# A change to a kernel

A Trainium2 kernel in Tile. Each change is traced through the code before it is run; then its result is given, and at the end why.

## The inputs

From the reference program:

~~~python
D_MODEL = 2048
BATCH = 1
SEQ = 512
DEPTH = 1
PLE_DIM = 256
A_HEADS = 16
A_KV_GROUPS = 4
A_REP = A_HEADS // A_KV_GROUPS
HEAD_DIM = 64
A_WIDTH = A_HEADS * HEAD_DIM
A_KV_WIDTH = A_KV_GROUPS * HEAD_DIM
CMP_LEN = 32
CMP_STRIDE = 16
CMP_RATIO = CMP_LEN // CMP_STRIDE
SEL_BLOCK = 64
SEL_TOP_N = 16
WINDOW = 512
Q_BLOCK = 128
FORCE_BONUS = 1000.0
B_WIDTH = D_MODEL // 2
B_GROUPS = 8
B_GROUP_DIM = B_WIDTH // B_GROUPS
B_CHUNK = 128
N_BRANCHES = 2
NEG = -1e30
EPS = 1e-6
IN_SPLITS = [A_WIDTH,
             6 * A_KV_WIDTH,
             3 * A_HEADS,
             A_WIDTH,
             2 * B_WIDTH,
             B_WIDTH,
             N_BRANCHES * D_MODEL]
IN_WIDTH = int(sum(IN_SPLITS))
SPLIT_IDX = [int(c) for c in np.cumsum(IN_SPLITS)[:-1]]
kernel_name = "hybrid_nsa_gmlp_gated_block"
_drawn_inputs = setup_inputs
def setup_inputs(seed: int = 0) -> dict:
    key = jax.random.key(seed)
    ks = jax.random.split(key, 24)
    f32 = jnp.float32
    nrm = lambda k, shape, sc: jax.random.normal(k, shape, f32) * sc
    L = DEPTH
    return {
        "x": nrm(ks[0], (BATCH, SEQ, D_MODEL), 1.0),
        "p": nrm(ks[1], (DEPTH, BATCH, SEQ, PLE_DIM), 1.0),
        "norm_g": 1.0 + nrm(ks[2], (L, D_MODEL), 0.05),
        "w_in": nrm(ks[3], (L, D_MODEL, IN_WIDTH), D_MODEL ** -0.5),
        "cmp_pe_k": nrm(ks[4], (L, CMP_LEN, HEAD_DIM), 0.1),
        "cmp_w1_k": nrm(ks[5], (L, CMP_LEN, HEAD_DIM, HEAD_DIM), (CMP_LEN * HEAD_DIM) ** -0.5),
        "cmp_w2_k": nrm(ks[6], (L, HEAD_DIM, HEAD_DIM), HEAD_DIM ** -0.5),
        "cmp_pe_v": nrm(ks[7], (L, CMP_LEN, HEAD_DIM), 0.1),
        "cmp_w1_v": nrm(ks[8], (L, CMP_LEN, HEAD_DIM, HEAD_DIM), (CMP_LEN * HEAD_DIM) ** -0.5),
        "cmp_w2_v": nrm(ks[9], (L, HEAD_DIM, HEAD_DIM), HEAD_DIM ** -0.5),
        "ln_v_g": 1.0 + nrm(ks[10], (L, B_WIDTH), 0.05),
        "ln_v_b": nrm(ks[11], (L, B_WIDTH), 0.02),
        "sgu_w": nrm(ks[12], (L, B_GROUPS, B_CHUNK, B_CHUNK), B_CHUNK ** -0.5),
        "sgu_b": 1.0 + nrm(ks[13], (L, B_GROUPS, B_CHUNK), 0.05),
        "w_up_a": nrm(ks[14], (L, A_WIDTH, D_MODEL), A_WIDTH ** -0.5),
        "w_up_b": nrm(ks[15], (L, B_WIDTH, D_MODEL), B_WIDTH ** -0.5),
        "w_out": nrm(ks[16], (L, D_MODEL, D_MODEL), D_MODEL ** -0.5),
        "w_ple": nrm(ks[17], (L, PLE_DIM, D_MODEL), PLE_DIM ** -0.5),
        "w_ple_gate": nrm(ks[18], (L, D_MODEL, D_MODEL), D_MODEL ** -0.5),
        "final_g": 1.0 + nrm(ks[19], (D_MODEL,), 0.05),
    }
def setup_inputs(seed=0):
    import zlib
    import numpy as np
    out = dict(_drawn_inputs(seed))
    spreads = {}
    factors = {'norm_g': 2.693,
     'cmp_pe_k': 8.0,
     'cmp_w1_k': 4.451,
     'cmp_w2_k': 4.421,
     'cmp_pe_v': 21.044,
     'ln_v_g': 8.0,
     'ln_v_b': 33.621,
     'sgu_b': 6.026}
    for name, (base, spread) in spreads.items():
        noise = np.random.default_rng([zlib.crc32(name.encode()), seed]).standard_normal(out[name].shape)
        drawn = base * np.exp(spread * noise) if base else spread * noise
        out[name] = __import__('jax').numpy.asarray(drawn.astype(out[name].dtype))
    for name, factor in factors.items():
        out[name] = (out[name] * factor).astype(out[name].dtype)
    return out
~~~

## The kernel

This version passes the check below.

~~~python
import math
from collections import deque
from contextlib import ExitStack
import numpy as np
import concourse.bass as bass
import concourse.tile as tile
from concourse import mybir
from concourse._compat import with_exitstack
from concourse.masks import make_identity
F32 = mybir.dt.float32
F32R = mybir.dt.float32r
BF16 = mybir.dt.bfloat16
AF = mybir.ActivationFunctionType
ALU = mybir.AluOpType
AX = mybir.AxisListType
PSUM = bass.MemoryType.PSUM
P = 128
S = 512
D = 2048
TT = S // P
KT = D // P
HEADS = 16
GROUPS = 4
HD = 64
NCMP = 32
EPS = 1e-6
MASKED = -3.0e32
C_Q, C_KV, C_G, C_ZA, C_UV, C_ZB, C_M = 0, 1024, 2560, 2608, 3632, 5680, 6704
SLOPE = [float(v) for v in np.power(
    np.float32(2.0), -8.0 * np.arange(1, HEADS + 1, dtype=np.float32) / HEADS).astype(np.float32)]
class Job:
    def __init__(self, name, kind, w, c0, cols, kt, act, evac, banks=None, tail=0):
        self.name, self.kind, self.w, self.c0, self.cols, self.kt = name, kind, w, c0, cols, kt
        self.act, self.evac, self.banks, self.tail = act, evac, banks, tail
        self.per_sub = max(1, 512 // cols)
        self.per_load = 2 * self.per_sub
@with_exitstack
def kernel_body(ctx: ExitStack, tc: tile.TileContext, x, p, norm_g, w_in,
                      pe_k, w1_k, w2_k, pe_v, w1_v, w2_v, ln_g, ln_b, sgu_w, sgu_b,
                      w_up_a, w_up_b, w_out, w_ple, w_ple_gate, final_g, out):
    nc = tc.nc
    x, out = x[0], out[0]
    p = p[0, 0]
    norm_g, w_in, ln_g, ln_b, sgu_w, sgu_b = norm_g[0], w_in[0], ln_g[0], ln_b[0], sgu_w[0], sgu_b[0]
    pe_k, w1_k, w2_k, pe_v, w1_v, w2_v = pe_k[0], w1_k[0], w2_k[0], pe_v[0], w1_v[0], w2_v[0]
    w_up_a, w_up_b, w_out, w_ple, w_ple_gate = w_up_a[0], w_up_b[0], w_out[0], w_ple[0], w_ple_gate[0]
    ctx.enter_context(tc.manual_schedule())
    const = ctx.enter_context(tc.tile_pool(name="const", bufs=1))
    stream = ctx.enter_context(tc.tile_pool(name="stream", bufs=3))
    acts = ctx.enter_context(tc.tile_pool(name="acts", bufs=1))
    psum = ctx.enter_context(tc.tile_pool(name="psum", bufs=2, space=PSUM))
    def bank(kind, name):
        return psum.tile([P, 512], F32, tag=kind, name=name)
    ident = const.tile([P, P], F32, name="ident")
    make_identity(nc, ident)
    eps_t = const.tile([P, 1], F32, name="eps_t")
    nc.gpsimd.memset(eps_t, EPS)
    warm = const.tile([P, 1], F32, name="warm")
    nc.scalar.activation(warm, eps_t, AF.Sqrt)
    ph_act = ExitStack()
    actp = ph_act.enter_context(tc.tile_pool(name="actp", bufs=1, side="right"))
    act_h = actp.tile([P, KT, S], F32R, name="act_h")
    act_l = actp.tile([P, KT, S], F32R, name="act_l")
    ob_h = acts.tile([P, 8, S], F32R, name="ob_h")
    ob_l = acts.tile([P, 8, S], F32R, name="ob_l")
    deferred = []
    def flush():
        todo = list(deferred)
        deferred.clear()
        for f in todo:
            f()
    def high(hi, src, scale=None):
        if scale is None:
            nc.scalar.copy(hi, src)
        else:
            nc.scalar.mul(hi, src, scale)
    def low(hi, lo, src, scale=None):
        if scale is None:
            nc.vector.tensor_tensor(out=lo, in0=src, in1=hi.bitcast(F32), op=ALU.subtract)
        else:
            nc.vector.scalar_tensor_tensor(out=lo, in0=src, scalar=scale, in1=hi.bitcast(F32),
                                           op0=ALU.mult, op1=ALU.subtract)
    def split(hi, lo, src, scale=None, later=False):
        high(hi, src, scale)
        if later:
            deferred.append(lambda: low(hi, lo, src, scale))
        else:
            low(hi, lo, src, scale)
    jobs, subs, loads = [], [], []
    background = deque()
    def add_job(job):
        first = 0
        while first < job.kt:
            n = min(job.per_load, job.kt - first)
            loads.append((job, first, n))
            for k in range(first, first + n, job.per_sub):
                subs.append((job, k, min(job.per_sub, first + n - k), len(loads) - 1))
            first += n
        jobs.append(job)
    raw, parts = {}, {}
    state = {"loads": 0, "high": 0, "low": 0}
    def load_to(i):
        while state["loads"] <= min(i, len(loads) - 1):
            job, k0, n = loads[state["loads"]]
            t = stream.tile([P, n, job.cols], F32, tag="raw", name="raw")
            nc.sync.dma_start(t, job.w[k0 * P:(k0 + n) * P, job.c0:job.c0 + job.cols]
                              .rearrange("(k p) c -> p k c", p=P))
            raw[state["loads"]] = (t, k0)
            state["loads"] += 1
    def split_to(i):
        while state["high"] <= min(i + 1, len(subs) - 1):
            job, k, n, li = subs[state["high"]]
            load_to(li + 1)
            t, k0 = raw[li]
            if k >= job.kt - job.tail:
                hi = f_tiles["th"][:, k - job.kt + job.tail:][:, :n]
            else:
                hi = stream.tile([P, n, job.cols], F32R, tag="hi", name="hi", bufs=4)
            src = t[:, k - k0:k - k0 + n]
            high(hi, src)
            parts[state["high"]] = [hi, None, src]
            state["high"] += 1
        while state["low"] <= min(i, len(subs) - 1):
            job, k, n, li = subs[state["low"]]
            pt = parts[state["low"]]
            if k >= job.kt - job.tail:
                pt[1] = f_tiles["tl"][:, k - job.kt + job.tail:][:, :n]
            else:
                pt[1] = stream.tile([P, n, job.cols], F32R, tag="lo", name="lo")
            low(*pt)
            state["low"] += 1
    done = set()
    def gemm():
        si = 0
        for job in jobs:
            if job.kind == "T":
                ps = bank("g", "ps_" + job.name)
            else:
                ps = [bank(b, f"ps_{job.name}{t}") for t, b in enumerate(job.banks)]
            k = 0
            while k < job.kt - job.tail:
                flush()
                split_to(si + 2 + (k if job.tail else 0))
                for _ in range(2):
                    if background:
                        background.popleft()()
                n = subs[si][2]
                hi, lo, _ = parts.pop(si)
                for j in range(n):
                    ah, al = job.act(k)
                    st, sp = k == 0, k == job.kt - 1
                    if job.kind == "T":
                        nc.tensor.matmul(ps, hi[:, j], ah, start=st, stop=False)
                        nc.tensor.matmul(ps, hi[:, j], al, start=False, stop=False)
                        nc.tensor.matmul(ps, lo[:, j], ah, start=False, stop=sp)
                        yield
                    else:
                        for t in range(TT):
                            o, sl = ps[t][:, :job.cols], slice(t * P, t * P + P)
                            nc.tensor.matmul(o, ah[:, sl], hi[:, j], start=st, stop=False)
                            nc.tensor.matmul(o, ah[:, sl], lo[:, j], start=False, stop=False)
                            nc.tensor.matmul(o, al[:, sl], hi[:, j], start=False, stop=sp)
                            if t < TT - 1:
                                yield
                        if not sp:
                            yield
                    k += 1
                si += 1
            if job.tail:
                split_to(si + job.tail - 1)
                wt = [parts.pop(si + i) for i in range(job.tail)]
                si += job.tail
                for t in range(TT):
                    sl = slice(t * P, t * P + P)
                    for i, (hi, lo, _) in enumerate(wt):
                        ah, al = job.act(k + i)
                        nc.tensor.matmul(ps[t], ah[:, sl], hi[:, 0], start=False, stop=False)
                        nc.tensor.matmul(ps[t], ah[:, sl], lo[:, 0], start=False, stop=False)
                        nc.tensor.matmul(ps[t], al[:, sl], hi[:, 0], start=False, stop=i == job.tail - 1)
                        yield
                    job.evac(ps, t)
            else:
                job.evac(ps)
            done.add(job.name)
            yield
    run = None
    def fill(n):
        for _ in range(n):
            if next(run, None) is None and False:
                return
    def finish(name):
        while name not in done:
            next(run)
        flush()
    ph_ab = ExitStack()
    mid = ph_ab.enter_context(tc.tile_pool(name="mid", bufs=1))
    ph_o = ExitStack()
    o32 = None
    def h_act(k):
        return act_h[:, k], act_l[:, k]
    vt = mid.tile([P, 2, TT, GROUPS, 2 * HD], F32R, name="vt")
    gates = mid.tile([P, TT, 48], F32, name="gates")
    kc_h = mid.tile([P, GROUPS, NCMP], F32R, name="kc_h")
    kc_l = mid.tile([P, GROUPS, NCMP], F32R, name="kc_l")
    vc = mid.tile([P, GROUPS, HD], F32, name="vc")
    def kk(b, g):
        return g * 2 + b
    def evac_k(b, a):
        def f(ps):
            g0, g1 = kk(b, 2 * a), kk(b, 2 * a + 1)
            lo_r, up_r = slice(0, 64), slice(64, 128)
            for dst, srow, g in ((lo_r, lo_r, g0), (up_r, up_r, g1), (up_r, lo_r, g0), (lo_r, up_r, g1)):
                nc.scalar.copy(ob_h[dst, g], ps[srow])
            for dst, srow, g in ((lo_r, lo_r, g0), (up_r, up_r, g1), (up_r, lo_r, g0), (lo_r, up_r, g1)):
                nc.vector.tensor_tensor(out=ob_l[dst, g], in0=ps[srow], in1=ob_h[srow, g].bitcast(F32),
                                        op=ALU.subtract)
        return f
    def evac_v(b):
        def f(ps):
            for t in range(TT):
                src = ps[t][:, :256].rearrange("p (g d) -> p g d", g=GROUPS)
                split(vt[:, b, t, :, 0:HD], vt[:, b, t, :, HD:], src)
                if b == 1:
                    nc.scalar.activation(gates[:, t], ps[t][:, 256:304], AF.Tanh, scale=0.5)
                    nc.vector.tensor_scalar(out=gates[:, t], in0=gates[:, t], scalar1=1.0, scalar2=0.5,
                                            op0=ALU.add, op1=ALU.mult)
        return f
    qs = {}
    def evac_q(ft):
        def f(ps):
            for hh in range(2):
                h = 2 * ft + hh
                sc = 0.125 / SLOPE[h]
                q = mid.tile([P, S], F32R, tag="qs", name=f"qs{h}", bufs=6)
                a = slice(64 * hh, 64 * hh + 64)
                b = slice(64 - 64 * hh, 128 - 64 * hh)
                split(q[a], q[b], ps[a], sc, later=True)
                qs[h] = q
        return f
    half_done = set()
    tmp_pool = {}
    def put_o(ft, sl, t):
        if (ft, sl.start) in half_done:
            nc.gpsimd.tensor_tensor(out=o32[:, ft, sl], in0=o32[:, ft, sl], in1=t, op=ALU.mult)
        else:
            nc.gpsimd.tensor_copy(o32[:, ft, sl], t)
            half_done.add((ft, sl.start))
    def evac_za(ft):
        def f(ps):
            t = tmp_pool["p"].tile([P, S], F32, tag="zt", name="zt", bufs=tmp_pool["n"])
            nc.scalar.activation(t, ps, AF.Tanh, scale=0.5)
            def gate():
                nc.vector.scalar_tensor_tensor(out=t, in0=t, scalar=1.0, in1=ps, op0=ALU.add, op1=ALU.mult)
                for sl in (slice(256, 512), slice(0, 256)):
                    put_o(ft, sl, t[:, sl])
            deferred.append(gate)
        return f
    xs, ys = ("g", "g", "s", "s"), ("t", "t", "o", "o")
    vs_b, vw_b = ("t", "t", "s", "s"), ("o", "o", "t", "t")
    tok = {}
    def evac_c(which, a):
        def f(ps):
            t = tok[which]
            g0, g1 = 2 * a, 2 * a + 1
            nc.scalar.copy(t[0:64, g0, 1:513], ps[0:64])
            nc.vector.tensor_copy(t[64:128, g1, 0:512], ps[64:128])
            nc.scalar.copy(t[64:128, g0, 0:512], ps[0:64])
            nc.vector.tensor_copy(t[0:64, g1, 1:513], ps[64:128])
        return f
    for a in range(2):
        add_job(Job(f"kc{a}", "T", w_in, C_KV + 128 * a, 128, KT, h_act, evac_c("k", a)))
    for a in range(2):
        add_job(Job(f"vc{a}", "T", w_in, C_KV + 256 + 128 * a, 128, KT, h_act, evac_c("v", a)))
    for b, c in ((0, 512), (1, 1024)):
        for a in range(2):
            add_job(Job(f"k{b}{a}", "T", w_in, C_KV + c + 128 * a, 128, KT, h_act, evac_k(b, a)))
    add_job(Job("vs", "N", w_in, C_KV + 768, 256, KT, h_act, evac_v(0), vs_b))
    add_job(Job("vw", "N", w_in, C_KV + 1280, 304, KT, h_act, evac_v(1), vw_b))
    def q_job(ft):
        add_job(Job(f"q{ft}", "T", w_in, C_Q + 128 * ft, 128, KT, h_act, evac_q(ft)))
    def z_job(ft):
        add_job(Job(f"za{ft}", "T", w_in, C_ZA + 128 * ft, 128, KT, h_act, evac_za(ft)))
    for s in "q0 q1 z0 q2 q3 z1 z2 q4 q5 z3 q6 q7 z4 z5 z6 z7".split():
        (q_job if s[0] == "q" else z_job)(int(s[1]))
    phase_b_units = 16 * 14
    c_tiles = {}
    def evac_vn(c):
        def f(ps):
            vn, st = c_tiles["vn"], c_tiles["st"]
            for t in range(TT):
                nc.scalar.activation(vn[:, t, 512 * c:512 * c + 512], ps[t], AF.Gelu_apprx_tanh)
                nc.vector.bn_stats(st[:, t, c], vn[:, t, 512 * c:512 * c + 512])
        return f
    def evac_u(ft):
        def f(ps):
            nc.scalar.activation(c_tiles["uz"][:, ft], ps, AF.Gelu_apprx_tanh)
        return f
    def evac_zb(ft):
        def f(ps):
            uz = c_tiles["uz"]
            t = tmp_pool["p"].tile([P, S], F32, tag="zt", name="zt", bufs=tmp_pool["n"])
            nc.scalar.activation(t, ps, AF.Tanh, scale=0.5)
            nc.vector.scalar_tensor_tensor(out=t, in0=t, scalar=1.0, in1=ps, op0=ALU.add, op1=ALU.mult)
            nc.vector.tensor_tensor(out=t, in0=t, in1=uz[:, ft], op=ALU.mult)
            split(ob_h[:, ft], ob_l[:, ft], t, 0.5)
        return f
    for c in range(2):
        add_job(Job(f"vn{c}", "N", w_in, C_UV + 1024 + 512 * c, 512, KT, h_act, evac_vn(c), (vs_b, vw_b)[c]))
    for ft in range(8):
        add_job(Job(f"u{ft}", "T", w_in, C_UV + 128 * ft, 128, KT, h_act, evac_u(ft)))
    for ft in range(8):
        add_job(Job(f"zb{ft}", "T", w_in, C_ZB + 128 * ft, 128, KT, h_act, evac_zb(ft)))
    oa = {}
    def oa_act(k):
        return oa["h"][:, k], oa["l"][:, k]
    def ob_act(k):
        return ob_h[:, k], ob_l[:, k]
    merge_tiles = {}
    def evac_gate(f, n):
        def e(ps):
            t = tmp_pool["p"].tile([P, S], F32, tag=f"sig{n}", name=f"sig{n}")
            nc.scalar.activation(t, ps, AF.Tanh, scale=0.5)
            merge_tiles[n] = t
            if f == KT - 1 and n == 1:
                for i in range(KT - 1):
                    background.append(merged_split(i))
        return e
    split_done = set()
    def merged_split(f):
        def e():
            split(act_h[:, f], act_l[:, f], merge_tiles["m"][:, f], 0.5)
            split_done.add(f)
            if len(split_done) == KT:
                for tt in range(TT):
                    nc.gpsimd.dma_start(x2[:, tt], x[tt * P:tt * P + P])
        return e
    def evac_up(f, n):
        def e(ps):
            t = merge_tiles[n]
            nc.vector.scalar_tensor_tensor(out=t, in0=t, scalar=1.0, in1=ps, op0=ALU.add, op1=ALU.mult)
            if n == 1:
                nc.gpsimd.tensor_tensor(out=merge_tiles["m"][:, f], in0=merge_tiles[0], in1=t, op=ALU.add)
                if f == KT - 1:
                    background.append(merged_split(f))
        return e
    for f in range(KT):
        add_job(Job(f"ma{f}", "T", w_in, C_M + 128 * f, 128, KT, h_act, evac_gate(f, 0)))
        add_job(Job(f"mb{f}", "T", w_in, C_M + D + 128 * f, 128, KT, h_act, evac_gate(f, 1)))
        add_job(Job(f"ua{f}", "T", w_up_a, 128 * f, 128, 8, oa_act, evac_up(f, 0)))
        add_job(Job(f"ub{f}", "T", w_up_b, 128 * f, 128, 8, ob_act, evac_up(f, 1)))
    def merged_act(k):
        while k not in split_done:
            background.popleft()()
        return act_h[:, k], act_l[:, k]
    def evac_out(cg):
        def e(ps):
            while len(split_done) < KT:
                background.popleft()()
            for t in range(TT):
                sl = x2[:, t, 512 * cg:512 * cg + 512]
                nc.vector.tensor_tensor(out=sl, in0=sl, in1=ps[t], op=ALU.add)
        return e
    add_job(Job("pl0", "N", w_ple, 0, 512, 2, lambda k: p_act(k), lambda ps: evac_ple(0)(ps), ys))
    for cg in range(4):
        add_job(Job(f"wo{cg}", "N", w_out, 512 * cg, 512, KT, merged_act, evac_out(cg), (xs, ys)[cg % 2]))
    def x2_act(k):
        return (oa["h"], oa["l"])[0][:, k] if k < 8 else ob_h[:, k - 8], \
            oa["l"][:, k] if k < 8 else ob_l[:, k - 8]
    f_tiles = {}
    def p_act(k):
        return f_tiles["ph"][:, k], f_tiles["pl"][:, k]
    def evac_ple(cg):
        def e(ps):
            t = f_tiles["pool"].tile([P, TT, 512], F32, tag="ple", name="ple")
            for i in range(TT):
                nc.scalar.copy(t[:, i], ps[i])
            f_tiles["ple"] = t
        return e
    def ple_add(cg, t, sg):
        nc.vector.scalar_tensor_tensor(out=sg, in0=sg, scalar=1.0, in1=f_tiles["ple"][:, t],
                                       op0=ALU.add, op1=ALU.mult)
        sl = x2[:, t, 512 * cg:512 * cg + 512]
        nc.vector.scalar_tensor_tensor(out=sl, in0=sg, scalar=0.5, in1=sl, op0=ALU.mult, op1=ALU.add)
        return sl
    def evac_ple_gate(cg):
        def e(ps):
            sg = [f_tiles["pool"].tile([P, 512], F32, tag="sg", name="sg", bufs=4) for _ in range(TT)]
            for t in range(TT):
                nc.scalar.activation(sg[t], ps[t], AF.Tanh, scale=0.5)
            for t in range(TT):
                sl = ple_add(cg, t, sg[t])
                def squares(t=t, sl=sl):
                    nc.scalar.activation(sg[t], sl, AF.Square, accum_out=f_tiles["ss"][:, t, cg:cg + 1])
                    nc.gpsimd.tensor_tensor(out=sl, in0=sl, in1=f_tiles["fg"][:, 512 * cg:512 * cg + 512], op=ALU.mult)
                background.append(squares)
        return e
    def evac_last(ps, t):
        ss, fg = f_tiles["ss"], f_tiles["fg"]
        sg = f_tiles["pool"].tile([P, 512], F32, tag="sg", name="sg", bufs=4)
        nc.scalar.activation(sg, ps[t], AF.Tanh, scale=0.5)
        if t == TT - 1:
            nc.scalar.activation(warm, eps_t, AF.Sqrt)
        sl = ple_add(3, t, sg)
        nc.scalar.activation(sg, sl, AF.Square, accum_out=ss[:, t, 3:4])
        if t == 0:
            return
        first = 0 if t == 1 else t
        r = f_tiles["pool"].tile([P, 2, 2], F32, tag="rs", name="rs")
        w = t + 1 - first
        nc.vector.tensor_reduce(out=r[:, 0, :w], in_=ss[:, first:t + 1], axis=AX.X, op=ALU.add)
        nc.scalar.activation(r[:, 1, :w], r[:, 0, :w], AF.Sqrt, bias=eps_t, scale=1.0 / D)
        nc.vector.reciprocal(r[:, 0, :w], r[:, 1, :w])
        for i in range(first, t + 1):
            rs = r[:, 0, i - first:i - first + 1]
            nc.vector.tensor_scalar(out=x2[:, i, :1536], in0=x2[:, i, :1536], scalar1=rs, scalar2=None, op0=ALU.mult)
            nc.vector.scalar_tensor_tensor(out=x2[:, i, 1536:], in0=x2[:, i, 1536:], scalar=rs, in1=fg[:, 1536:],
                                           op0=ALU.mult, op1=ALU.mult)
            nc.sync.dma_start(out[i * P:i * P + P], x2[:, i])
        if t == TT - 2:
            nc.scalar.activation(warm, eps_t, AF.Tanh)
    for cg in range(4):
        if cg:
            add_job(Job(f"pl{cg}", "N", w_ple, 512 * cg, 512, 2, p_act, evac_ple(cg), ys))
        add_job(Job(f"pg{cg}", "N", w_ple_gate, 512 * cg, 512, KT, x2_act,
                    evac_ple_gate(cg) if cg < 3 else evac_last, xs, tail=0 if cg < 3 else 8))
    run = gemm()
    with tc.tile_pool(name="xin", bufs=4, side="right") as xin:
        xt = [xin.tile([P, D], F32, tag="xt", name=f"xt{t}") for t in range(TT)]
        gb = xin.tile([P, D], F32, name="gb", bufs=1)
        nc.sync.dma_start(xt[0], x[0:P])
        nc.sync.dma_start(gb, bass.AP(tensor=norm_g.tensor, offset=norm_g.offset, ap=[[0, P], [1, D]]))
        for t in range(1, TT):
            nc.sync.dma_start(xt[t], x[t * P:t * P + P])
        load_to(1)
        def normalise(t):
            sq = xin.tile([P, D], BF16, tag="sq", name="sq", bufs=1)
            st = xin.tile([P, 2], F32, tag="st", name="st")
            nc.scalar.activation(sq, xt[t], AF.Square, accum_out=st[:, 0:1])
            nc.scalar.activation(st[:, 1:2], st[:, 0:1], AF.Sqrt, bias=eps_t, scale=1.0 / D)
            nc.vector.reciprocal(st[:, 0:1], st[:, 1:2])
            nc.vector.scalar_tensor_tensor(out=xt[t], in0=xt[t], scalar=st[:, 0:1], in1=gb,
                                           op0=ALU.mult, op1=ALU.mult)
        normalise(0)
        for t in range(TT):
            if t + 1 < TT:
                normalise(t + 1)
            else:
                split_to(1)
            for kg in range(4):
                b = bank("st"[kg % 2], "ps_x")
                for j in range(4):
                    k = 4 * kg + j
                    nc.tensor.transpose(b[:, j * P:j * P + P], xt[t][:, k * P:k * P + P], ident)
                bv = b.rearrange("p (k t) -> p k t", k=4)
                split(act_h[:, 4 * kg:4 * kg + 4, t * P:t * P + P], act_l[:, 4 * kg:4 * kg + 4, t * P:t * P + P], bv)
    orow = ph_o.enter_context(tc.tile_pool(name="orow", bufs=1, side="right"))
    o32 = orow.tile([P, 8, S], F32, name="o32")
    b0 = mid.tile([P, S], F32, name="b0")
    c0 = mid.tile([P, TT, NCMP], F32, name="c0")
    cm = mid.tile([P, NCMP], F32, name="cm")
    nc.gpsimd.iota(b0, pattern=[[1, S]], base=-384, channel_multiplier=-1, allow_small_or_imprecise_dtypes=True)
    nc.gpsimd.affine_select(out=b0, in_=b0, pattern=[[-1, S]], compare_op=ALU.is_ge, fill=MASKED,
                            base=384, channel_multiplier=1)
    nc.gpsimd.iota(c0, pattern=[[-P, TT], [16, NCMP]], base=31, channel_multiplier=-1,
                   allow_small_or_imprecise_dtypes=True)
    nc.gpsimd.affine_select(out=c0, in_=c0, pattern=[[P, TT], [-16, NCMP]], compare_op=ALU.is_ge, fill=MASKED,
                            base=-31, channel_multiplier=1)
    nc.gpsimd.memset(cm, 1.0)
    nc.gpsimd.affine_select(out=cm, in_=cm, pattern=[[-16, NCMP]], compare_op=ALU.is_ge, fill=0.0,
                            base=-31, channel_multiplier=1)
    with tc.tile_pool(name="cmp", bufs=1) as cmp:
        w1t, w2t, pet = {}, {}, {}
        for n, w1, w2, pe in (("k", w1_k, w2_k, pe_k), ("v", w1_v, w2_v, pe_v)):
            w1t[n] = cmp.tile([P, 16, HD], F32, name="w1" + n)
            nc.gpsimd.dma_start(w1t[n], w1.rearrange("l d e -> (l d) e").rearrange("(m p) e -> p m e", p=P))
            w2t[n] = cmp.tile([HD, 2, HD], F32, name="w2" + n)
            pet[n] = cmp.tile([NCMP, 2, HD], F32, name="pe" + n)
            for i in range(2):
                nc.gpsimd.dma_start(w2t[n][:, i], w2)
                nc.gpsimd.dma_start(pet[n][:, i], pe)
            tok[n] = cmp.tile([P, GROUPS, 546], F32, name="tok" + n)
            nc.gpsimd.memset(tok[n][:, :, 512:546], 0.0)
            nc.gpsimd.memset(tok[n][:, :, 0:1], 0.0)
        finish("kc1")
        for n in "kv":
            b = bank("t", "ps_pe")
            nc.tensor.transpose(b[:, :NCMP], pet[n].rearrange("l i d -> l (i d)"), ident[:NCMP, :NCMP])
            nc.vector.tensor_copy(tok[n][0:64, 0, 513:545], b[0:64, :NCMP])
            nc.vector.tensor_copy(tok[n][64:128, 0, 512:544], b[64:128, :NCMP])
        finish("vc1")
        hid = {}
        def hidden(n):
            b = bank("o", "ps_hid")
            o = b[:HD, :132].rearrange("p (g n) -> p g n", g=GROUPS)
            for m in range(16):
                nc.tensor.matmul(o, w1t[n][:, m], tok[n][:, :, 1 + 2 * m:2 + 2 * m + 512:16],
                                 start=m == 0, stop=m == 15)
                if m % 4 == 3:
                    fill(1)
            c = cmp.tile([HD, 1], F32, name="c" + n)
            nc.vector.tensor_copy(c, b[:HD, 32:33])
            y = cmp.tile([HD, GROUPS, NCMP], F32, name="y" + n)
            nc.vector.tensor_scalar(out=y, in0=o[:, :, :NCMP], scalar1=c, scalar2=None, op0=ALU.add)
            t = cmp.tile([HD, GROUPS, NCMP], F32, name="t" + n)
            nc.scalar.activation(t, y, AF.Tanh, scale=0.5)
            nc.vector.scalar_tensor_tensor(out=y, in0=t, scalar=1.0, in1=y, op0=ALU.add, op1=ALU.mult)
            if n == "k":
                h = cmp.tile([HD, GROUPS, NCMP], F32, name="hidk")
                nc.vector.tensor_scalar(out=h, in0=y, scalar1=0.5, scalar2=None, op0=ALU.mult)
            else:
                h = cmp.tile([HD, GROUPS, 4, NCMP], F32, name="hidv")
                for r in range(4):
                    nc.vector.tensor_scalar(out=h[:, :, r], in0=y, scalar1=0.5, scalar2=None, op0=ALU.mult)
            hid[n] = h
        fill(4)
        hidden("k")
        fill(6)
        hidden("v")
        fill(6)
        b = bank("o", "ps_kc")
        nc.tensor.matmul(b[:, :128], w2t["k"].rearrange("e i f -> e (i f)"),
                         hid["k"].rearrange("e g n -> e (g n)"), start=True, stop=True)
        split(kc_h, kc_l, b[:, :128].rearrange("p (g n) -> p g n", g=GROUPS))
        b = bank("o", "ps_vc")
        for g in range(GROUPS):
            nc.tensor.matmul(b[:, g * HD:g * HD + HD], hid["v"][:, g].rearrange("e r n -> e (r n)"),
                             w2t["v"][:, 0], start=True, stop=True)
        nc.vector.tensor_copy(vc, b[:, :256].rearrange("p (g d) -> p g d", g=GROUPS))
        finish("q1")
    ph_b = ph_ab.enter_context(ExitStack())
    att = ph_b.enter_context(tc.tile_pool(name="att", bufs=1))
    tmp_pool.update(p=att, n=1)
    kcp = att.tile([P, 2, 224], F32R, name="kcp")
    vcb = att.tile([P, 2, P], F32, name="vcb")
    nc.vector.memset(kcp.bitcast(F32), 0.0)
    nc.gpsimd.memset(vcb, 0.0)
    slots = []
    for ft in range(8):
        slots += [(ft, 3, (0,)), (ft, 3, (1,)), (ft, 2, (0,)), (ft, 2, (1,)), (ft, 1, (0, 1)), (ft, 0, (0, 1))]
    prob, obank, oc_t, pct_t = {}, {}, {}, {}
    MOVE = {}
    def scores(s):
        ft, i, br = slots[s]
        finish(f"q{ft}")
        g, n = ft // 2, (i + 1) * P
        st = att.tile([P, 2, 2, 2], F32, tag="st", name="st", bufs=6)
        pts = []
        for hh in range(2):
            h = 2 * ft + hh
            b = bank("s", "ps_s")
            q = qs[h][:, i * P:i * P + P]
            o = b[:, :len(br) * n].rearrange("p (b n) -> p b n", b=len(br))
            s0 = kk(br[0], g)
            nc.tensor.matmul(o, q, ob_h[:, s0:s0 + len(br), :n], start=True, stop=False)
            nc.tensor.matmul(o, q, ob_l[:, s0:s0 + len(br), :n], start=False, stop=True)
            pt = att.tile([P, S], F32, tag="prob", name="prob", bufs=6)
            for j in range(len(br)):
                nc.vector.tensor_tensor_reduce(
                    out=pt[:, j * n:j * n + n], in0=o[:, j], in1=b0[:, 512 - n:], scale=-SLOPE[h], scalar=3.0e38,
                    op0=ALU.add, op1=ALU.min, accum_out=st[:, 0, j, hh:hh + 1])
            pts.append(pt)
        def exps():
            for hh in range(2):
                for j in range(len(br)):
                    sl = pts[hh][:, j * n:j * n + n]
                    nc.scalar.activation(sl, sl, AF.Exp, bias=st[:, 0, j, hh:hh + 1], scale=-1.0,
                                         accum_out=st[:, 1, j, hh:hh + 1])
        deferred.append(lambda: deferred.append(exps))
        prob[s] = (pts, st)
    def weigh(s):
        ft, i, br = slots[s]
        n, nb = (i + 1) * P, len(br)
        pts, st = prob[s]
        nc.vector.reciprocal(st[:, 1, :nb], st[:, 1, :nb])
        gv = gates[:, i].rearrange("p (b h) -> p b h", b=3)[:, 1 + br[0]:1 + br[0] + nb, 2 * ft:2 * ft + 2]
        nc.vector.tensor_tensor(out=st[:, 0, :nb], in0=st[:, 1, :nb], in1=gv, op=ALU.mult)
        for hh in range(2):
            for j in range(nb):
                sl = pts[hh][:, j * n:j * n + n]
                nc.vector.tensor_scalar(out=sl, in0=sl, scalar1=st[:, 0, j, hh:hh + 1], scalar2=None, op0=ALU.mult)
    def blocks(s):
        ft, i, br = slots[s]
        if i == 0:
            return [[(0, 0), (1, 0)]]
        res = []
        for j in range(len(br)):
            ks = list(range(i + 1))
            for a in range(0, len(ks), 2):
                res.append([(j, k) for k in ks[a:a + 2]])
        return res
    moved = {}
    def transpose_probs(s, bi):
        ft, i, br = slots[s]
        n = (i + 1) * P
        pts, _ = prob[s]
        bl = blocks(s)[bi]
        b = bank("t", "ps_t")
        for e, (j, k) in enumerate(bl):
            for hh in range(2):
                c = j * n + k * P
                nc.tensor.transpose(b[:, (2 * e + hh) * P:(2 * e + hh + 1) * P], pts[hh][:, c:c + P], ident)
        w = 256 * len(bl)
        hi = att.tile([P, S], F32R, tag="pth", name="pth", bufs=3)
        lo = att.tile([P, S], F32R, tag="ptl", name="ptl", bufs=3)
        split(hi[:, :w], lo[:, :w], b[:, :w], later=True)
        moved[s, bi] = (hi, lo)
    def values(s, bi):
        ft, i, br = slots[s]
        g = ft // 2
        bl = blocks(s)
        hi, lo = moved.pop((s, bi))
        if i % 2 == 1 and br[0] == 0 and bi == 0:
            obank[ft, i // 2] = bank("o", "ps_o")
        o = obank[ft, i // 2][:, (i % 2) * 256:(i % 2) * 256 + 256]
        for e, (j, k) in enumerate(bl[bi]):
            w = vt[:, br[j], k, g]
            first = br[j] == 0 and bi == 0 and e == 0
            last = br[j] == 1 and bi == len(bl) - 1 and e == len(bl[bi]) - 1
            nc.tensor.matmul(o, w, hi[:, e * 256:e * 256 + 256], start=first, stop=False)
            nc.tensor.matmul(o, w, lo[:, e * 256:e * 256 + 256], start=False, stop=last)
        if i % 2 == 0 and br[-1] == 1 and bi == len(bl) - 1:
            fold(ft, i // 2)
    def fold(ft, hf):
        o = obank.pop((ft, hf)).rearrange("p (i h q) -> p i h q", i=2, h=2)
        t = att.tile([P, S], F32, tag="zt", name="fold")[:, :256].rearrange("p (i q) -> p i q", i=2)
        sl = slice(256 * hf, 256 * hf + 256)
        nc.scalar.copy(t[0:64], o[64:128, :, 0])
        nc.scalar.copy(t[64:128], o[0:64, :, 1])
        def add():
            nc.vector.tensor_tensor(out=t[0:64], in0=t[0:64], in1=o[0:64, :, 0], op=ALU.add)
            nc.vector.tensor_tensor(out=t[64:128], in0=t[64:128], in1=o[64:128, :, 1], op=ALU.add)
            tf = t.rearrange("p i q -> p (i q)")
            nc.gpsimd.tensor_tensor(out=tf, in0=tf, in1=oc_t[ft][:, sl], op=ALU.add)
            put_o(ft, sl, tf)
        deferred.append(add)
    def cmp_keys(g):
        for j, t in ((0, kc_h), (1, kc_l)):
            nc.gpsimd.tensor_copy(kcp[:, j, 96:128], t[:, g].bitcast(F32))
    def cmp_scores(g):
        for ft in (2 * g, 2 * g + 1):
            finish(f"q{ft}")
        b = bank("s", "ps_c")
        for r in range(4):
            for j in range(2):
                nc.tensor.matmul(b, kcp[:, j, 96 - 32 * r:224 - 32 * r], qs[4 * g + r],
                                 start=r == 0 and j == 0, stop=r == 3 and j == 1)
        t = att.tile([P, S], F32, tag="ct", name="ct")
        nc.scalar.copy(t, b)
        pct_t["s"] = t
    def cmp_softmax(g):
        b = bank("s", "ps_c")
        for i in range(TT):
            nc.tensor.transpose(b[:, i * P:i * P + P], pct_t["s"][:, i * P:i * P + P], ident)
        c = att.tile([P, TT, 4, NCMP], F32, tag="ct", name="cs")
        st = att.tile([P, 2, TT, 4], F32, tag="cst", name="cst", bufs=2)
        nc.scalar.copy(c, b.rearrange("p (i r n) -> p i r n", i=TT, r=4))
        def exps():
            for r in range(4):
                nc.scalar.activation(c[:, :, r], c[:, :, r], AF.Exp, scale=SLOPE[4 * g + r])
        def shift():
            nc.vector.tensor_tensor(out=c, in0=c, in1=c0.unsqueeze(2).to_broadcast([P, TT, 4, NCMP]), op=ALU.add)
            nc.vector.tensor_reduce(out=st[:, 0], in_=c, axis=AX.X, op=ALU.max)
            nc.vector.tensor_tensor(out=c, in0=c, in1=st[:, 0].unsqueeze(3).to_broadcast([P, TT, 4, NCMP]),
                                    op=ALU.subtract)
            deferred.append(exps)
        deferred.append(shift)
        pct_t["c"] = (c, st)
    def cmp_weigh(g):
        c, st = pct_t["c"]
        nc.vector.tensor_reduce(out=st[:, 0], in_=c, axis=AX.X, op=ALU.add)
        nc.vector.reciprocal(st[:, 0], st[:, 0])
        nc.vector.tensor_tensor(out=st[:, 1], in0=st[:, 0], in1=gates[:, :, 4 * g:4 * g + 4], op=ALU.mult)
        nc.gpsimd.tensor_tensor(out=c, in0=c, in1=st[:, 1].unsqueeze(3).to_broadcast([P, TT, 4, NCMP]), op=ALU.mult)
        nc.gpsimd.tensor_tensor(out=c[:, 0], in0=c[:, 0], in1=cm.unsqueeze(1).to_broadcast([P, 4, NCMP]), op=ALU.mult)
    def cmp_transpose(g):
        c, _ = pct_t["c"]
        b = bank("s", "ps_c")
        for i in range(TT):
            nc.tensor.transpose(b[:, i * P:i * P + P], c[:, i].rearrange("p r n -> p (r n)"), ident)
        t = att.tile([P, S], F32, tag="pct", name="pct")
        nc.scalar.copy(t, b)
        pct_t["p"] = t
        for r in range(4):
            nc.gpsimd.tensor_copy(vcb[32 * r:32 * r + 32, r // 2, (r % 2) * HD:(r % 2) * HD + HD],
                                  vc[32 * r:32 * r + 32, g])
    def cmp_values(ft):
        b = bank("s", "ps_c")
        nc.tensor.matmul(b, vcb[:, ft % 2], pct_t["p"], start=True, stop=True)
        t = att.tile([P, S], F32, tag="oc", name="oc")
        nc.scalar.copy(t, b)
        oc_t[ft] = t
    off_pe = (cmp_keys, cmp_weigh, weigh)
    cmp_keys(0)
    for f in (cmp_scores, cmp_softmax, cmp_weigh, cmp_transpose):
        fill(5)
        flush()
        f(0)
    n = len(slots)
    credit, per_period = 0.0, (phase_b_units - 20) / (n + 0.5)
    for s in range(n + 3):
        events = []
        if s < n:
            ft, j = slots[s][0], s % 6
            events.append((scores, s))
        if 1 <= s <= n:
            events.append((weigh, s - 1))
        tq = [(transpose_probs, s - 2, bi) for bi in range(len(blocks(s - 2)))] if 2 <= s <= n + 1 else []
        vq = [(values, s - 3, bi) for bi in range(len(blocks(s - 3)))] if s >= 3 else []
        events += tq[:1] + vq[:1]
        if s < n:
            if ft % 2 == 1 and ft < 7 and j == 3:
                events.append((cmp_keys, (ft + 1) // 2))
            if ft % 2 == 1 and ft < 7 and j == 5:
                events.append((cmp_scores, (ft + 1) // 2))
            if ft % 2 == 0 and ft > 0 and j in (0, 1, 3):
                events.append(({0: cmp_softmax, 1: cmp_weigh, 3: cmp_transpose}[j], ft // 2))
            if j == (3 if ft % 2 else 4):
                events.append((cmp_values, ft))
        events += tq[1:] + vq[1:]
        share = per_period / sum(e[0] not in off_pe for e in events)
        for e in events:
            if e[0] not in off_pe:
                flush()
            e[0](*e[1:])
            if e[0] not in off_pe:
                credit += share
                fill(int(credit))
                credit -= int(credit)
    finish("za7")
    flush()
    ph_ab.close()
    oap = ctx.enter_context(tc.tile_pool(name="oap", bufs=1))
    oa["h"] = oap.tile([P, 8, S], F32R, name="oa_h")
    oa["l"] = oap.tile([P, 8, S], F32R, name="oa_l")
    for ft in range(8):
        background.append(lambda ft=ft: split(oa["h"][:, ft], oa["l"][:, ft], o32[:, ft], 0.5))
    with tc.tile_pool(name="mlp", bufs=1) as mlp:
        vn = mlp.tile([P, TT, 1024], F32, name="vn")
        st = mlp.tile([P, TT, 2, 6], F32, name="bst")
        ws = mlp.tile([P, 8, P], F32, name="ws")
        bs = mlp.tile([P, 8, P], F32, name="bs")
        tri = mlp.tile([P, P], F32, name="tri")
        c_tiles.update(vn=vn, st=st)
        nc.sync.dma_start(ws, sgu_w.rearrange("g t s -> t g s"))
        nc.sync.dma_start(bs, bass.AP(tensor=sgu_b.tensor, offset=sgu_b.offset, ap=[[0, P], [P, 8], [1, P]]))
        nc.gpsimd.memset(tri, 1.0)
        nc.gpsimd.affine_select(out=tri, in_=tri, pattern=[[1, P]], compare_op=ALU.is_ge, fill=0.0,
                                base=0, channel_multiplier=-1)
        fill(16)
        for hf in range(2):
            b = bank("o", "ps_w")
            for j in range(4):
                nc.tensor.transpose(b[:, j * P:j * P + P], ws[:, 4 * hf + j], ident)
            nc.vector.tensor_tensor(out=ws[:, 4 * hf:4 * hf + 4], in0=b.rearrange("p (g t) -> p g t", g=4),
                                    in1=tri.unsqueeze(1).to_broadcast([P, 4, P]), op=ALU.mult)
        while background:
            fill(4)
        ph_o.close()
        with tc.tile_pool(name="uzp", bufs=1) as uzp:
            uz = uzp.tile([P, 8, S], F32, name="uz")
            c_tiles["uz"] = uz
            tmp_pool.update(p=uzp, n=2)
            mv = uzp.tile([P, TT, 2], F32, name="mv")
            sd = uzp.tile([P, TT], F32, name="sd")
            zt0 = uzp.tile([P, S], F32, tag="zt", name="zt0", bufs=2)
            nc.gpsimd.memset(zt0[:, 0:1], 0.0)
            with tc.tile_pool(name="lnp", bufs=1) as lnp:
                lg = lnp.tile([P, 1024], F32, name="lg")
                lb = lnp.tile([P, 1024], F32, name="lb")
                for t, src in ((lg, ln_g), (lb, ln_b)):
                    nc.sync.dma_start(t, bass.AP(tensor=src.tensor, offset=src.offset, ap=[[0, P], [1, 1024]]))
                finish("vn1")
                for t in range(TT):
                    nc.vector.bn_aggr(mv[:, t], st[:, t])
                nc.scalar.activation(sd, mv[:, :, 1], AF.Sqrt, bias=eps_t)
                nc.vector.reciprocal(sd, sd)
                for t in range(TT):
                    nc.vector.tensor_scalar(out=vn[:, t], in0=vn[:, t], scalar1=mv[:, t, 0:1], scalar2=sd[:, t:t + 1],
                                            op0=ALU.subtract, op1=ALU.mult)
                    nc.gpsimd.tensor_tensor(out=vn[:, t], in0=vn[:, t], in1=lg, op=ALU.mult)
                    nc.gpsimd.tensor_tensor(out=vn[:, t], in0=vn[:, t], in1=lb, op=ALU.add)
            for g in range(8):
                finish(f"u{g}")
                if g < 2:
                    continue
                for gg in ((0, 1, 2) if g == 2 else (g,)):
                    b = bank("st"[gg % 2], "ps_sv")
                    for c in range(TT):
                        nc.tensor.matmul(b[:, c * P:c * P + P], vn[:, c, gg * P:gg * P + P], ws[:, gg],
                                         start=True, stop=True)
                    sv = vn[:, :, gg * P:gg * P + P]
                    nc.vector.tensor_tensor(out=sv, in0=b.rearrange("p (c t) -> p c t", c=TT),
                                            in1=bs[:, gg].unsqueeze(1).to_broadcast([P, TT, P]), op=ALU.add)
                    nc.gpsimd.tensor_tensor(out=uz[:, gg].rearrange("p (c t) -> p c t", c=TT),
                                            in0=uz[:, gg].rearrange("p (c t) -> p c t", c=TT), in1=sv, op=ALU.mult)
                    fill(3)
            finish("zb7")
    mp = ctx.enter_context(tc.tile_pool(name="mp", bufs=1))
    m32 = mp.tile([P, KT, S], F32, name="m32")
    merge_tiles["m"] = m32
    x2 = m32.rearrange("p f t -> p (f t)").rearrange("p (t c) -> p t c", t=TT)
    fp = ctx.enter_context(tc.tile_pool(name="fp", bufs=1))
    f_tiles["ph"] = fp.tile([P, 2, S], F32R, name="ph")
    f_tiles["pl"] = fp.tile([P, 2, S], F32R, name="pl")
    f_tiles["ss"] = fp.tile([P, TT, 4], F32, name="ss")
    with tc.tile_pool(name="sigp", bufs=2) as sigp:
        tmp_pool["p"] = sigp
        p_nat = sigp.tile([P, TT, 256], F32, name="p_nat", bufs=1)
        nc.gpsimd.dma_start(p_nat, p.rearrange("(t p) c -> p t c", p=P))
        finish("ua8")
        for j in range(2):
            b = bank("o", "ps_p")
            for t in range(TT):
                nc.tensor.transpose(b[:, t * P:t * P + P], p_nat[:, t, j * P:j * P + P], ident)
            split(f_tiles["ph"][:, j], f_tiles["pl"][:, j], b)
        finish(f"ub{KT - 1}")
    ple0 = ctx.enter_context(tc.tile_pool(name="ple0", bufs=1))
    f_tiles["pool"] = ple0
    free_banks = {0: "gs", 1: "to", 2: "gs", 3: "to"}
    for cg in range(4):
        finish(f"wo{cg}")
        if cg == 3:
            ph_act.close()
            fq = f_tiles["pool"] = ctx.enter_context(tc.tile_pool(name="fq", bufs=2))
            fg = f_tiles["fg"] = fq.tile([P, D], F32, name="fg", bufs=1)
            nc.gpsimd.dma_start(fg, bass.AP(tensor=final_g.tensor, offset=final_g.offset, ap=[[0, P], [1, D]]))
            f_tiles["th"] = fq.tile([P, 8, 512], F32R, name="th", bufs=1)
            f_tiles["tl"] = fq.tile([P, 8, 512], F32R, name="tl", bufs=1)
        fill(6)
        for j in range(4):
            k = 4 * cg + j
            b = bank(free_banks[cg][j % 2], "ps_x2")
            for t in range(TT):
                nc.tensor.transpose(b[:, t * P:t * P + P], x2[:, t, k * P:k * P + P], ident)
            h, l = x2_act(k)
            split(h, l, b)
            if cg < 3:
                fill(4)
            else:
                fill(8)
    finish("pg3")
_INS = ["x", "p", "norm_g", "w_in", "cmp_pe_k", "cmp_w1_k", "cmp_w2_k", "cmp_pe_v", "cmp_w1_v", "cmp_w2_v",
        "ln_v_g", "ln_v_b", "sgu_w", "sgu_b", "w_up_a", "w_up_b", "w_out", "w_ple", "w_ple_gate", "final_g"]
_OUTS = [((1, 512, 2048), "float32")]
def kernel(**inputs):
    import concourse.bacc as _bacc
    from concourse.bass_utils import run_bass_kernel_spmd as _run
    nc = _bacc.Bacc("TRN2", target_bir_lowering=False, num_devices=1)
    arrays, args = {}, []
    for name in _INS:
        a = np.ascontiguousarray(inputs[name])
        arrays[f"in_{name}_dram"] = a
        args.append(nc.dram_tensor(f"in_{name}_dram", a.shape, mybir.dt.from_np(a.dtype), kind="ExternalInput").ap())
    for i, (shape, dtype) in enumerate(_OUTS):
        dt = mybir.dt.from_np(np.dtype(dtype))
        args.append(nc.dram_tensor(f"out_{i}_dram", shape, dt, kind="ExternalOutput").ap())
    with tile.TileContext(nc) as tc:
        kernel_body(tc, *args)
    r = _run(nc, [arrays], core_ids=[0])
    return r.results[0]["out_0_dram"]
~~~

## The check

Each version is built for the chip and then run in the instruction-level simulator with its race detector on. The run must end, and the outputs must be finite and agree with the reference within bounds. A version can fail by a data race, a semaphore race, a deadlock, NaN or inf, wrong values, a read of memory that it has not written, or a refusal by the build. The simulator fills memory that was never written with NaN and refuses most reads of bytes that still belong to an earlier tile. Tile gives a tile its slot at its first write; tiles of one tag take their slots in the order in which the code first writes them, while other ready work may be reordered; a deadlock over slots is found when the kernel is built.

## Change 1, to the kernel above

~~~diff
--- before.py
+++ after.py
@@ -153,7 +153,8 @@
                         nc.tensor.matmul(ps, hi[:, j], ah, start=st, stop=False)
                         nc.tensor.matmul(ps, hi[:, j], al, start=False, stop=False)
                         nc.tensor.matmul(ps, lo[:, j], ah, start=False, stop=sp)
-                        yield
+                        if not sp:
+                            yield
                     else:
                         for t in range(TT):
                             o, sl = ps[t][:, :job.cols], slice(t * P, t * P + P)
@@ -280,7 +281,7 @@
         add_job(Job(f"q{ft}", "T", w_in, C_Q + 128 * ft, 128, KT, h_act, evac_q(ft)))
     def z_job(ft):
         add_job(Job(f"za{ft}", "T", w_in, C_ZA + 128 * ft, 128, KT, h_act, evac_za(ft)))
-    for s in "q0 q1 z0 q2 q3 z1 z2 q4 q5 z3 q6 q7 z4 z5 z6 z7".split():
+    for s in "q0 q1 z0 q2 q3 z1 q4 q5 z2 z3 q6 q7 z4 z5 z6 z7".split():
         (q_job if s[0] == "q" else z_job)(int(s[1]))
     phase_b_units = 16 * 14
     c_tiles = {}
@@ -692,11 +693,11 @@
     off_pe = (cmp_keys, cmp_weigh, weigh)
     cmp_keys(0)
     for f in (cmp_scores, cmp_softmax, cmp_weigh, cmp_transpose):
-        fill(5)
+        fill(4)
         flush()
         f(0)
     n = len(slots)
-    credit, per_period = 0.0, (phase_b_units - 20) / (n + 0.5)
+    credit, per_period = 0.0, (phase_b_units - 16) / (n + 0.5)
     for s in range(n + 3):
         events = []
         if s < n:
~~~

### Trace

1. The hunks in order.
 - In `gemm`, a "T" job no longer yields after its last k. The last matmul triple, `job.evac(ps)` and the final `yield` become one unit.
 - The job list goes from `z1 z2 q4 q5 z3` to `z1 q4 q5 z2 z3`. This touches tag "qs" (6 slots), tag "zt" (1 slot), bank tag "g" and the `o32` halves.
 - The four starting fills go from 5 to 4 units.
 - `per_period` becomes (224 - 16)/48.5, with `n = len(slots)` = 48.

2. Units per "T" job with kt = 16. Before, there were 16 yields for k plus one after `evac`, so 17. After, k = 0..14 give 15 plus one, so 16. `finish("q1")` stops at the yield after `done.add("q1")`. The earlier fills (4+4+6+4+6 = 24) cannot pass q1, since k00..k11, vs, vw, q0 and q1 all stand between. Phase B therefore starts exactly at z0, and 14 jobs lie ahead (z0..z7 and q2..q7): 238 units before, 224 after.

3. Starting fills: 4 x 4 = 16 units, so z0 ends exactly before `cmp_transpose(0)`. Counted from the loop start, the ends are q2 16, q3 32, z1 48, q4 64, q5 80, z2 96, z3 112, q6 128, q7 144, z4 160, z5 176, z6 192, z7 208. The rate is 208/48.5 = 4.28866 units per period.

4. Does an earlier q job take a "qs" slot whose old tile is still to be read?
 - q2's tiles 4 and 5 are fresh.
 - q3 (unit 32, s = 7) takes the slots of qs0/1, last read by `scores(5)`.
 - q4 (unit 64, s = 14) takes those of qs2/3, last read by `scores(11)`.
 - q5 (unit 80, s = 18) takes those of qs4/5, last read by `scores(17)`, the first event of s = 17.
 - q6 (s = 29) follows `scores(23)`, and q7 (s = 33) follows `scores(29)`.

 `cmp_scores(1)`, (2) and (3) run at s = 11, 23 and 35, after their q jobs. No `finish` forces extra units. The reorder holds.

5. Moving z2 later: `put_o` picks copy or multiply through `half_done`, and both orders give the same product. Its Pool accesses to `o32` are tracked by the tile framework. The deferred `gate` is flushed before the next "T" job's matmul and before each PE event, so bank "g" is not held across a job.

6. Does the new rate stay inside the 14 jobs? The loop is `for s in range(n + 3)`, 51 periods, and every one, including s = 48, 49 and 50, has PE events that hand out the full share. Total: 51 x 4.28866 = 218.7 units, plus 16 = 234, against 224 available. The old numbers were 51 x 4.206 = 214.5, plus 20 = 234.5, against 238, which stopped inside za7. The new version runs about ten units into the next job, `vn0`.

7. Job `vn0` is kind "N" with banks `vs_b` = ("t","t","s","s"), 512 columns. Each unit issues one t of k = 0 and first-writes one bank. The start of s = 48 is at 205.86. Its PE events are two transposes of slot 46 and two `values` of slot 45, share 1.072. After them the totals are 206.93, 208.00, 209.07 and 210.14. Unit 208 ends za7, unit 209 writes `ps_vn00` (tag "t") and unit 210 writes `ps_vn01` (tag "t"). A rounding at 208.00 moves one unit by one event only.

8. At s = 49 the first event is `transpose_probs(47, 0)`, which calls `bank("t", "ps_t")`. The psum pool has `bufs=2`, and both "t" slots now belong to `vn0`. They free only after `evac_vn(0)` reads them, following the last matmul of k = 15, some 60 units later in the code. The transpose needs a slot that PE work behind it must free, and `ctx.enter_context(tc.manual_schedule())` keeps the written order.

9. Could reordering rescue it by running vn0's remaining matmuls first? `evac_vn` writes `c_tiles["vn"]`, a tile of pool "mlp" opened after `ph_ab.close()` has released "mid" and "att". Even if its address were free, the next "t" tile stands ahead of that work in PE's written order. The Trainium skill's TensorE page says matmuls start and complete in program order, with only LDWEIGHTS pulled ahead, so the hardware queue does not help either. The wait closes on itself.

10. Weighing: the job reorder is sound. The certain fault is the unit budget. Ten surplus units start `vn0`, which holds both "t" banks before the last probability transpose. The cycle over PSUM slots should be found at the build, before any value is computed, so the forecast is a deadlock.

Verdict before the run: it deadlocks (chance of passing: 4 in 100).

### Result

The version deadlocked.

~~~text
DeadlockException: Deadlock detected!
Tile ps_t_5023 (needed by I-5024, InstMatmult from kernel.py::602) is waiting for a slot of tag 't' of pool 'psum' (bufs=2); all of that tag's slots are held by ps_vn00_4996, ps_vn01_4997.
If the tiles on a line above must be live at the same time, raise bufs= for their tag or give some of them another tag.
  line 858, in kernel: with tile.TileContext(nc) as tc:
~~~

## Trying a fix

Steps 6 to 8 found it: the slots of tag 't' that ps_t_5023 needs are held by ps_vn00_4996 and ps_vn01_4997, first written by surplus units. A repair must hand out at most 208 units over 51 periods; only the divisor n + 0.5 needs mending.

~~~diff
--- before.py
+++ after.py
@@ -698,5 +698,5 @@
         f(0)
     n = len(slots)
-    credit, per_period = 0.0, (phase_b_units - 16) / (n + 0.5)
+    credit, per_period = 0.0, (phase_b_units - 16) / (n + 3)
     for s in range(n + 3):
         events = []
~~~

The loop now hands out 51 x 208/51 = 208 units, ending with za7, so vn0 stays unstarted. The slower rate must not make a finish spend extra units: before cmp_scores(3) at s = 35 the total is 142.75 + 3 x 0.68 = 144.78, past q7's 144. Rounding cannot reach 209. The q slots are taken later, after their readers. What remains is a slot or ordering fault that the deadlock hid. Chance of passing: 90 in 100.

The patched version passed the check.

The run confirms that the message is gone with the reorder, the shorter jobs and the four-unit fills all kept; the patched version was not run on a chip. For the check the patch cures the fault, giving up only the faster rate. The try's "must hand out at most 208 units" is too strict: one more unit after the last event of s = 50 would meet no further request for a "t" bank.

## Why change 1 failed

The rule, from the check's text, is that tiles of one tag are first written in the order of the code. Both slots of tag 't' come free only when `evac_vn(0)` has read them, and that work is written behind the loop's last transpose. So the loop may not start vn0's first two banks while a probability transpose is still to come. The original had the same 48.5 divisor. It was protected by 238 units against 20 + 214.5 and one more, which `finish("q5")` in `cmp_scores(2)` forces at s = 23 (counted from the loop start, q5 ends at unit 99, and 98 have been handed out).

On a chip. The build stops while the instructions are being ordered, so no program exists and nothing reaches a chip.

The trace in hindsight. The forecast of a deadlock was right. Steps 6 to 8 decided it, and the message confirms the tag, the waiting tile and both holders.

One number in step 6 is short: the old version's 234.5 leaves out the unit that `finish("q5")` forces at s = 23, so it is about 235.5, still inside za7. The reorder cleared in steps 4 and 5 is kept in the patched version, which passed; that run bears it out at the slower rate, together with the other hunks and not alone.

To carry over. When a change removes yields from a generator that is drained by a computed rate, multiply the rate by the real number of loop periods, add any units that `finish` calls force, and compare the sum with the units left. If it overruns, check which bank tags the next job takes while the loop still needs them.
